# A change to a kernel

A Trainium2 kernel in Tile for eight cores. Each change is traced through the code before it is run; then its result is given, and at the end why.

## The inputs

From the reference program:

~~~python
D_MODEL = 1024
BATCH = 1
SEQ = 512
DEPTH = 2
N_MIXERS = 2
N_SSD_LAYERS = (DEPTH + 1) // 2
N_ATTN_LAYERS = DEPTH // 2
SSD_EXPAND = 2
SSD_D_INNER = SSD_EXPAND * D_MODEL
SSD_HEADDIM = 64
SSD_HEADS = SSD_D_INNER // SSD_HEADDIM
SSD_D_STATE = 128
SSD_GROUPS = 8
SSD_HPG = SSD_HEADS // SSD_GROUPS
SSD_CONV = 5
SSD_CHUNK = 128
SSD_GN = SSD_GROUPS * SSD_D_STATE
SSD_CONV_DIM = SSD_D_INNER + 2 * SSD_GN
SSD_IN_DIM = SSD_D_INNER + SSD_CONV_DIM + 2 * SSD_HEADS
ATTN_HEADS = 8
ATTN_HEAD_DIM = 64
ATTN_V_HEAD = 2 * ATTN_HEAD_DIM
ATTN_QK_DIM = ATTN_HEADS * 2 * ATTN_HEAD_DIM
ATTN_V_DIM = ATTN_HEADS * ATTN_V_HEAD
ATTN_IN_DIM = 2 * ATTN_QK_DIM + 2 * ATTN_V_DIM
Q_BLOCK = 128
REL_BUCKETS = 32
REL_MAX_DIST = 128
RMS_EPS = 1e-6
kernel_name = "bidir_hybrid_ssd_diffattn_trunk"
_drawn_inputs = setup_float32
def setup_float32(seed: int = 0) -> dict:
    key = jax.random.key(0)
    ks = jax.random.split(key, 20)
    f32 = jnp.float32
    nrm = lambda k, shape, scale: jax.random.normal(k, shape, f32) * scale
    NS, NA = N_SSD_LAYERS, N_ATTN_LAYERS
    x = jax.random.normal(ks[0], (BATCH, SEQ, D_MODEL), f32)
    norm_w = 1.0 + nrm(ks[1], (DEPTH, D_MODEL), 0.1)
    ssd_w_in = nrm(ks[2], (NS, D_MODEL, SSD_IN_DIM), D_MODEL ** -0.5)
    ssd_conv_w = nrm(ks[3], (NS, SSD_CONV, SSD_CONV_DIM), SSD_CONV ** -0.5)
    ssd_conv_b = nrm(ks[4], (NS, SSD_CONV_DIM), 0.02)
    dt0 = jnp.exp(jax.random.uniform(ks[5], (NS, 2, SSD_HEADS), f32)
                  * (math.log(0.1) - math.log(0.001)) + math.log(0.001))
    ssd_dt_bias = dt0 + jnp.log(-jnp.expm1(-dt0))
    ssd_a_log = jnp.log(jax.random.uniform(ks[6], (NS, 2, SSD_HEADS), f32, 1.0, 16.0))
    ssd_d = 1.0 + nrm(ks[7], (NS, SSD_HEADS), 0.1)
    ssd_norm_w = 1.0 + nrm(ks[8], (NS, SSD_D_INNER), 0.1)
    ssd_w_out = nrm(ks[9], (NS, SSD_D_INNER, D_MODEL), SSD_D_INNER ** -0.5)
    attn_w_in = nrm(ks[10], (NA, D_MODEL, ATTN_IN_DIM), D_MODEL ** -0.5)
    attn_q_norm = 1.0 + nrm(ks[11], (NA, ATTN_HEAD_DIM), 0.1)
    attn_k_norm = 1.0 + nrm(ks[12], (NA, ATTN_HEAD_DIM), 0.1)
    attn_lambda = nrm(ks[13], (NA, 4, ATTN_HEAD_DIM), 0.1)
    attn_subln = 1.0 + nrm(ks[14], (NA, ATTN_V_HEAD), 0.1)
    attn_w_out = nrm(ks[15], (NA, ATTN_V_DIM, D_MODEL), ATTN_V_DIM ** -0.5)
    rel_bias = nrm(ks[16], (REL_BUCKETS, ATTN_HEADS), 0.5)
    return {"x": x, "norm_w": norm_w,
            "ssd_w_in": ssd_w_in, "ssd_conv_w": ssd_conv_w, "ssd_conv_b": ssd_conv_b,
            "ssd_dt_bias": ssd_dt_bias, "ssd_a_log": ssd_a_log, "ssd_d": ssd_d,
            "ssd_norm_w": ssd_norm_w, "ssd_w_out": ssd_w_out,
            "attn_w_in": attn_w_in, "attn_q_norm": attn_q_norm, "attn_k_norm": attn_k_norm,
            "attn_lambda": attn_lambda, "attn_subln": attn_subln, "attn_w_out": attn_w_out,
            "rel_bias": rel_bias}
def setup_float32(seed=0):
    import zlib
    import numpy as np
    out = dict(_drawn_inputs(seed))
    spreads = {}
    factors = {'attn_q_norm': 3.129, 'attn_k_norm': 3.475, 'attn_lambda': 8.0}
    for name, (base, spread) in spreads.items():
        noise = np.random.default_rng([zlib.crc32(name.encode()), seed]).standard_normal(out[name].shape)
        drawn = base * np.exp(spread * noise) if base else spread * noise
        out[name] = __import__('jax').numpy.asarray(drawn.astype(out[name].dtype))
    for name, factor in factors.items():
        out[name] = (out[name] * factor).astype(out[name].dtype)
    return out
def setup_inputs():
    return {k: jnp.asarray(v).astype(jnp.bfloat16) for k, v in setup_float32(0).items()}
~~~

## The kernel

This version passes the check below. Parts that the changes do not touch are left out, as marked.

~~~python
import math
import ml_dtypes
import numpy as np
import concourse.bass as bass
from concourse import mybir
from concourse.kernels.custom_comms.operand import DstId, remote_transfer
from concourse.libnrt import PhysicalAddress
from concourse.replica_groups import get_dma_mask_from_physical, logical_to_physical_core_id
BF = mybir.dt.bfloat16
F32 = mybir.dt.float32
AF = mybir.ActivationFunctionType
OP = mybir.AluOpType
AX = mybir.AxisListType.X
ALL = ("core_a", "core_b", "hbm")
EPS = 1e-6
LAM_INIT = 0.8 - 0.6 * math.exp(-0.3)
def input_shard_spec():
    return {
        "ssd_dt_bias": (None, None, ALL),
        "ssd_a_log": (None, None, ALL),
        "ssd_d": (None, ALL),
        "rel_bias": (None, ALL),
    }
# ... lines 24 to 39 left out
    at = 0
# ... lines 41 to 45 left out
def _onehot():
    rel = np.arange(1024) - 511
    n = np.abs(rel)
    large = 8 + sum((n >= t).astype(np.int64) for t in (12, 16, 23, 32, 46, 64, 91))
    bucket = (rel > 0) * 16 + np.where(n < 8, n, large)
    oh = (np.arange(32)[:, None] == bucket[None, :]).astype(np.float32)
    return oh.astype(ml_dtypes.bfloat16)
def kernel(tc, ins, outs):
# ... lines 54 to 59 left out
    with (
# ... lines 61 to 63 left out
        tc.tile_pool(name="dr", bufs=1, space=bass.MemoryType.DRAM) as dr,
# ... lines 65 to 67 left out
    ):
        def S(shape, dt, name, tag=None):
            return sb.tile(shape, dt, name=name, tag=tag or name)
        def P(name, shape=(128, 512), dt=F32):
            return pp.tile(list(shape), dt, name=name, tag="bank")
        mm = nc.tensor.matmul
        V, A, G, T = nc.vector, nc.scalar, nc.gpsimd, nc.tensor
# ... lines 75 to 77 left out
        C = lambda n: cst[:, cc_[n] : cc_[n] + 128]
        ident = C("id")
# ... lines 80 to 84 left out
        G.dma_start(out=vra[:], in_=ins["norm_w"][:, :].rearrange("a (k n) -> (a k) n", n=128))
        G.dma_start(out=cst[:, 0:256], in_=cdram[:, 0:256])
# ... lines 87 to 118 left out
        G.dma_start(out=vr[22:24, :], in_=cb[0, bass.ds(pg_ * 256, 256)].rearrange("(b n) -> b n", b=2))
        G.dma_start(out=sm[:, 0:8], in_=ins["ssd_dt_bias"][0].flatten().partition_broadcast(128))
        G.dma_start(out=sm[:, 8:16], in_=ins["ssd_a_log"][0].flatten().partition_broadcast(128))
        G.dma_start(out=smd[:], in_=ins["ssd_d"][0].partition_broadcast(128))
# ... lines 123 to 145 left out
        awo = S([128, 8, 1024], BF, "awo")
        awod = ins["attn_w_out"][0].rearrange("(k p) n -> p k n", p=128)
        epst = S([128, 1], F32, "epst")
        V.memset(epst[:], EPS)
        A.preload_act_table_set("natural_log_exp_and_others")
        def rsq(dst, src, n, tmp):
            A.activation(tmp, src, AF.Ln, bias=epst[0 : tmp.shape[0], :], scale=1.0 / n)
            A.activation(dst, tmp, AF.Exp, scale=-0.5)
        def warm(n, pw=None):
            pw = pw or P("pw")
            for _ in range(n):
                mm(pw[:] if len(pw.shape) == 2 else pw[:].rearrange("p a b -> p (a b)"), wzero[:, 0:128], wzero[:], start=True, stop=True)
# ... lines 158 to 173 left out
        dD = S([128, 4, 128], BF, "dD")
        def mk_dg(eng, m):
            for j in range(5):
                row = j * 2 + m if m < 2 else 10 + j * 2 + (m - 2)
                eng.tensor_scalar(out=dg[:, m, j, :], in0=ident, scalar1=vt[:, row : row + 1],
                                  scalar2=None, op0=OP.mult)
        pX = [P(f"pX{m}") for m in range(4)]
        pdt, pdr = P("pdt", (128, 32)), P("pdr", (128, 4))
        def in_mm(m, k):
            lw = wzx[:, k, 1, m * 128 : m * 128 + 128] if m < 2 else wbc[:, k, m - 2, :]
            mm(pX[m][:], lw, xw[:, k], start=(k == 0), stop=(k == 7))
        def sumsq(k):
            for i in range(4):
                mm(pdr[:, i : i + 1], sq[:, k, i * 128 : i * 128 + 128], C("ones")[:, 0:1],
                   start=(k == 0 and i == 0), stop=(k == 7), skip_group_check=True)
# ... lines 189 to 207 left out
        rtt = S([128, 4], F32, "rtt")
        rsq(rt[:], pdr[:], 1024, rtt[:])
        aneg = S([128, 8], F32, "aneg")
        rdg = S([128, 2, 4, 128], BF, "rdg", "L")
# ... lines 212 to 214 left out
        V.tensor_tensor(out=rtl[:], in0=rt[:], in1=rth_[:], op=OP.subtract)
        for i in range(4):
            A.activation(rdg[:, 1, i], ident, AF.Copy, scale=rtl[:, i : i + 1])
            V.tensor_scalar(out=rdg[:, 0, i], in0=ident, scalar1=rt[:, i : i + 1], scalar2=None, op0=OP.mult)
        for k in range(4):
            in_mm(2, k)
# ... lines 221 to 234 left out
        V.tensor_copy(smf[:], sm[:])
        A.activation(aneg[:], smf[:, 8:16], AF.Exp)
        u = S([128, 4, 8], F32, "u")
        ua = S([128, 4, 8], F32, "ua")
        dt = S([128, 4, 8], F32, "dt")
        Ab = S([128, 4, 8], BF, "Ab")
        V.tensor_tensor(out=u[:], in0=pdt[:].rearrange("p (a b) -> p a b", a=4),
                        in1=rt[:].unsqueeze(2).to_broadcast([128, 4, 8]), op=OP.mult)
        V.tensor_tensor(out=u[:], in0=u[:], in1=smf[:, 0:8].unsqueeze(1).to_broadcast([128, 4, 8]), op=OP.add)
        V.tensor_scalar(out=aneg[:], in0=aneg[:], scalar1=-1.0, scalar2=None, op0=OP.mult)
        A.activation(ua[:], u[:], AF.Abs)
        A.activation(ua[:], ua[:], AF.Exp, scale=-1.0)
        A.activation(ua[:], ua[:], AF.Ln, bias=1.0)
        V.scalar_tensor_tensor(out=dt[:], in0=u[:], scalar=0.0, in1=ua[:], op0=OP.max, op1=OP.add)
        V.tensor_tensor(out=Ab[:], in0=dt[:], in1=aneg[:].unsqueeze(1).to_broadcast([128, 4, 8]), op=OP.mult)
        rbc = S([128, 512], F32, "rbc")
        A.copy(rbc[:].rearrange("p (a b) -> p a b", a=4), prb[:])
        V.tensor_tensor(out=xb[:, 0, 2:514], in0=pX[0][:], in1=rbc[:], op=OP.mult)
        V.tensor_tensor(out=xb[:, 1, 2:514], in0=pX[1][:], in1=rbc[:], op=OP.mult)
        V.tensor_tensor(out=xb[:, 2, 2:514], in0=pX[2][:], in1=rbc[:], op=OP.mult)
        V.tensor_tensor(out=xb[:, 3, 2:514], in0=pX[3][:], in1=rbc[:], op=OP.mult)
        V.tensor_scalar(out=rth[:], in0=rt[:], scalar1=0.5, scalar2=None, op0=OP.mult)
        V.tensor_copy(smdf[:], smd[:])
        pairs = [(0, c, e) for c in range(1, 4) for e in range(c)] + [
# ... lines 259 to 261 left out
        for n, (d, c, e) in enumerate(pairs):
            o = pe[:, n * 4 : n * 4 + 4]
            between = list(range(e + 1, c)) if d == 0 else list(range(c + 1, e))
            mm(o, C(f"v{d}"), Ab[:, e, d * 4 : d * 4 + 4], start=True, stop=(not between))
            for q, j in enumerate(between):
                mm(o, C("ones"), Ab[:, j, d * 4 : d * 4 + 4], start=False, stop=(q == len(between) - 1))
        for d in range(2):
            mm(pe[:, 48 + d * 16 : 64 + d * 16].rearrange("p (a b) -> p a b", a=4), C(f"u{d}"),
               Ab[:, :, d * 4 : d * 4 + 4], start=True, stop=True)
        wde = S([128, 12, 4], F32, "wde")
        A.activation(wde[:].rearrange("p a b -> p (a b)"), pe[:, 0:48], AF.Exp)
        ec = S([128, 2, 4, 4], F32, "ec")
        A.activation(ec[:].rearrange("p d a b -> p (d a b)"), pe[:, 48:80], AF.Exp)
        A.preload_act_table_set("silu_and_others")
        n0 = 0
# ... lines 277 to 280 left out
        Tt = S([128, 4, 2, 4, 128], BF, "Tt")
        def mk_T(eng, c, d):
            eng.tensor_tensor(out=Tt[:, c, d], in0=C(f"u{d}").unsqueeze(1).to_broadcast([128, 4, 128]),
                              in1=Ab[:, c, d * 4 : d * 4 + 4].unsqueeze(2).to_broadcast([128, 4, 128]), op=OP.mult)
        for c, d in ((0, 0), (0, 1), (1, 0), (2, 0), (3, 0)):
            mk_T(G, c, d)
        for h in range(4):
            G.tensor_scalar(out=dD[:, h, :], in0=ident, scalar1=smdf[:, h : h + 1], scalar2=None, op0=OP.mult)
        for c, d in ((1, 1), (2, 1), (3, 1)):
            mk_T(V, c, d)
        sT = S([128, 4, 512], BF, "sT")
        def conv(m):
            pc = P("pc")
            for j in range(5):
                mm(pc[:], dg[:, m, j], xb[:, m, j : j + 512], start=(j == 0), stop=(j == 4))
            bcol = 22 + m if m < 2 else 18 + m
            A.activation(sT[:, m], pc[:], AF.Silu, bias=vt[:, bcol : bcol + 1])
        xs = S([128, 4, 256], BF, "xs")
        Bt = S([128, 4, 128], BF, "Bt")
        def flip_tok(m, dst, eng=None):
            pt = P("pt", (128, 4, 128), BF)
            for c in range(4):
                T.transpose(pt[:, c], sT[:, m, c * 128 : c * 128 + 128], ident)
            if eng is A:
                A.copy(dst, pt[:])
            else:
                V.tensor_copy(dst, pt[:])
        BT, CT = sT[:, 2], sT[:, 3]
        pL = []
        def mk_pl(c):
            pl = P("pl", (128, 4, 128))
            mm(pl[:], C("v0"), Tt[:, c, 0], start=True, stop=False)
            mm(pl[:], C("v1"), Tt[:, c, 1], start=False, stop=True)
            pL.append(pl)
        conv(0)
        conv(1)
        flip_tok(0, xs[:, :, 0:128], A)
        conv(2)
        flip_tok(1, xs[:, :, 128:256], A)
        pvt_ = P("pvt_", (128, 19), BF)
        T.transpose(pvt_[:], vr2[:], ident[0:19, 0:19])
        V.tensor_copy(vt2[:], pvt_[:])
        sw = S([128, 1], F32, "sw")
        V.tensor_tensor(out=sw[:], in0=vt2[:, 16:17], in1=vt2[:, 17:18], op=OP.mult)
        V.tensor_scalar(out=sw[:], in0=sw[:], scalar1=0.125, scalar2=None, op0=OP.mult)
        sub = S([128, 1], F32, "sub")
        V.tensor_scalar(out=sub[:], in0=vt2[:, 18:19], scalar1=1.0 - LAM_INIT, scalar2=None, op0=OP.mult)
        lp = S([128, 2, 64], F32, "lp")
        l4 = lamr[:].rearrange("p (a b c) -> p a b c", a=2, b=2)
        V.tensor_tensor(out=lp[:], in0=l4[:, :, 0], in1=l4[:, :, 1], op=OP.mult)
        ls = S([128, 2], F32, "ls")
        V.reduce_sum(out=ls[:], in_=lp[:], axis=AX)
        xsh = xs[:].rearrange("p c (h q) -> p c h q", h=4)
        Xe = S([128, 12, 4, 64], BF, "Xe")
        def mk_Xe(eng, n):
            d, c, e = pairs[n]
            eng.tensor_tensor(out=Xe[:, n], in0=xsh[:, e],
                              in1=wde[:, n].unsqueeze(2).to_broadcast([128, 4, 64]), op=OP.mult)
        Xd = S([128, 4, 2, 4, 64], BF, "Xd")
        M = S([128, 4, 2, 4, 128], BF, "M", "sq")
# ... lines 341 to 343 left out
        L = S([128, 4, 4, 128], BF, "L")
# ... lines 345 to 352 left out
        def z_row(i):
            if i % 2 == 0:
                pz.append(P(f"pz{i // 2}"))
            for k in range(8):
                mm(pz[i // 2][:, i % 2 * 256 : i % 2 * 256 + 256], xw[:, k, i * 128 : i * 128 + 128],
                   wzx[:, k, 0, :], start=(k == 0), stop=(k == 7))
        def mk_Xd(c):
            V.tensor_tensor(out=Xd[:, c], in0=xsh[:, c].unsqueeze(1).to_broadcast([128, 2, 4, 64]),
                            in1=dt[:, c].rearrange("p (d h) -> p d h", d=2).unsqueeze(3).to_broadcast([128, 2, 4, 64]),
                            op=OP.mult)
        def mk_M(c):
            V.tensor_tensor(out=M[:, c], in0=L[:, c].unsqueeze(1).to_broadcast([128, 2, 4, 128]),
                            in1=Gm[:, c].unsqueeze(2).to_broadcast([128, 2, 4, 128]), op=OP.mult)
        def mk_zs(ip):
            for i in (ip * 2, ip * 2 + 1):
                A.activation(th[:, i], pz[ip][:, (i % 2) * 256 : (i % 2) * 256 + 256], AF.Tanh, scale=rth[:, i : i + 1])
            isl = slice(ip * 2, ip * 2 + 2)
            V.scalar_tensor_tensor(out=zs[:, isl].rearrange("p a b -> p (a b)"),
                                   in0=th[:, isl].rearrange("p a b -> p (a b)"), scalar=1.0, in1=pz[ip][:],
                                   op0=OP.add, op1=OP.mult)
        def mk_P(d, c):
            pst = P("pst", (128, 256))
            src = [(n, e) for n, (dd, c2, e) in enumerate(pairs) if dd == d and c2 == c]
            for q, (n, e) in enumerate(src):
                mm(pst[:], Bt[:, e], Xe[:, n].rearrange("p a b -> p (a b)"), start=(q == 0), stop=(q == len(src) - 1))
            A.copy(Pst[:, d, c], pst[:])
        def mk_Q(d, c):
            pq_ = P("pq_", (128, 256))
            mm(pq_[:], CT[:, c * 128 : c * 128 + 128], Pst[:, d, c], start=True, stop=True)
            V.tensor_tensor(out=Qs[:, d, c].rearrange("p (h q) -> p h q", h=4),
                            in0=pq_[:].rearrange("p (h q) -> p h q", h=4),
                            in1=ec[:, d, c].unsqueeze(2).to_broadcast([128, 4, 64]), op=OP.mult)
        def mk_y(c):
            py = P("py", (128, 256))
            dirs = [d for d in range(2) if (d, c) in targets]
            for h in range(4):
                o = py[:, h * 64 : h * 64 + 64]
                hs = slice(h * 64, h * 64 + 64)
                mm(o, dD[:, h], xs[:, c, hs], start=(h == 0), stop=False, skip_group_check=True)
            for h in range(4):
                o = py[:, h * 64 : h * 64 + 64]
                mm(o, M[:, c, 0, h], Xd[:, c, 0, h], start=False, stop=False, skip_group_check=True)
                mm(o, M[:, c, 1, h], Xd[:, c, 1, h], start=False, stop=False, skip_group_check=True)
            for d in dirs:
                mm(py[:], ident, Qs[:, d, c], start=False, stop=(d == dirs[-1]), skip_group_check=True)
            V.scalar_tensor_tensor(out=yg[:, c, 0:256], in0=py[:], scalar=rth[:, c : c + 1], in1=zs[:, c],
                                   op0=OP.mult, op1=OP.mult)
            A.activation(ysq[:], yg[:, c, 0:256], AF.Square, accum_out=yg[:, c, 256:258].bitcast(F32))
        yr = S([64, 8, 272], BF, "yr")
        with tc.collective(replica_groups=groups, shared_outs=[yr[:]], sems=1) as cc:
            (s1,) = cc.sems
            inc = 0
            def send_y(c):
                return cc.remote_dma_broadcast_einops(
                    yr[c * 16 : c * 16 + 16, :, 0:258].bitcast(F32), yg[:, c, 0:258].bitcast(F32), remote_sem=s1,
                    rearrange="R (S q) c -> S q R c")
            conv(3)
# ... lines 410 to 415 left out
            for c in range(4):
                cs = slice(c * 128, c * 128 + 128)
                mm(pg[:, cs], BT[:, cs], CT[:, cs], start=True, stop=True)
            for d in range(2):
                V.tensor_tensor(out=Gm[:, :, d], in0=pg[:].rearrange("p (a b) -> p a b", a=4),
# ... lines 421 to 424 left out
            for c in range(4):
                A.activation(L[:, c], pL[c][:], AF.Exp)
            A.activation(ls[:], ls[:], AF.Exp)
            mk_P(1, 0)
            mk_P(0, 1)
# ... lines 430 to 455 left out
            A.preload_act_table_set("natural_log_exp_and_others")
            nlam = S([128, 1], F32, "nlam")
            V.scalar_tensor_tensor(out=nlam[:], in0=ls[:, 1:2], scalar=-LAM_INIT, in1=ls[:, 0:1], op0=OP.add, op1=OP.subtract)
            mk_y(2)
            inc += send_y(2)
            mk_y(3)
            inc += send_y(3)
            vrow = S([1, 1024], BF, "vrow")
            for q in range(2):
                pvr = P("pvr", (1, 512))
                mm(pvr[:], rb[:], oh[:, q * 512 : q * 512 + 512], start=True, stop=True)
                A.copy(vrow[:, q * 512 : q * 512 + 512], pvr[:])
            vdr = dr.tile([1, 1024], BF, name="vdr")
            nc.sync.dma_start(out=vdr[:], in_=vrow[:])
            W = S([128, 896], BF, "W")
            va = vdr[:]
            nc.sync.dma_start(out=W[:], in_=bass.AP(va.tensor, va.offset, [[1, 128], [1, 896]]))
            for q in range(2):
                A.dma_start(out=awo[:, q * 2 : q * 2 + 2], in_=awod[:, q * 2 : q * 2 + 2])
            cc.wait_inc(s1, inc, acquire=[yr[:]])
        pieces = [(0, 3), (3, 6), (6, 8)]
        php = [P(f"ph{n}", (128, b - a, 64)) for n, (a, b) in enumerate(pieces)]
        for (a, b), pt in zip(pieces, php):
            for m in range(a, b):
                mm(pt[:, m - a], xo[:, m * 128 : m * 128 + 128], ident[0:64, 0:64], start=(m == a), stop=False,
                   skip_group_check=True)
        for k in range(0, 3):
            V.tensor_scalar(out=aw[:, k].rearrange("p a b -> p (a b)"), in0=aw[:, k].rearrange("p a b -> p (a b)"),
                            scalar1=vta[:, 8 + k : 9 + k], scalar2=None, op0=OP.mult)
        warm(3)
        ss2 = S([64, 1], F32, "ss2")
        V.reduce_sum(out=ss2[:], in_=yr[:, :, 256:258].bitcast(F32).rearrange("p r o -> p (r o)"), axis=AX)
        ss2t = S([64, 1], F32, "ss2t")
        warm(5)
        rsq(ss2[:], ss2[:], 2048, ss2t[:])
        D2 = S([64, 64], BF, "D2")
        V.tensor_scalar(out=D2[:], in0=ident[0:64, 0:64], scalar1=ss2[:], scalar2=None, op0=OP.mult)
        yT = S([128, 16, 64], BF, "yT")
        for hf in range(4):
            pyt = P("pyt", (128, 4, 64))
            for t in range(4):
                R = hf * 2 + t // 2
                mm(pyt[:, t], yr[:, R, (t % 2) * 128 : (t % 2) * 128 + 128], D2[:], start=True, stop=True)
            V.tensor_tensor(out=yT[:, hf * 4 : hf * 4 + 4], in0=pyt[:],
                            in1=vt2[:, hf * 4 : 4 + hf * 4].unsqueeze(2).to_broadcast([128, 4, 64]), op=OP.mult)
        def scale_aw(ks):
            for k in ks:
                V.tensor_scalar(out=aw[:, k].rearrange("p a b -> p (a b)"), in0=aw[:, k].rearrange("p a b -> p (a b)"),
                                scalar1=vta[:, 8 + k : 9 + k], scalar2=None, op0=OP.mult)
        scale_aw((3,))
        warm(1)
        hb = S([128, 8, 64], BF, "hb")
        hlo = S([128, 8, 64], BF, "hlo")
        sq3 = S([128, 8, 64], BF, "sq3")
        rg = S([128, 2, 64], F32, "rg")
        r3t = S([128, 64], F32, "r3t")
        hgs = [S([128, 8, b - a, 64], BF, f"hg{n}", t) for n, ((a, b), t) in enumerate(zip(pieces, ("xT", "wbc", "hg2")))]
        rgr = S([128, 8, 2, 64], F32, "rgr")
        with tc.collective(replica_groups=groups, shared_outs=[h[:] for h in hgs] + [rgr[:]], sems=4) as cc:
            sR = cc.sems[3]
            incs = []
            for n, (a, b) in enumerate(pieces):
                for t0 in (0, 4, 8, 12):
                    for m in range(a, b):
                        for t in range(t0, t0 + 4):
                            mm(php[n][:, m - a], wo[:, t, m * 128 : m * 128 + 128], yT[:, t], start=False,
                               stop=(t == 15), skip_group_check=True)
                V.tensor_copy(hb[:, a:b], php[n][:])
                A.activation(sq3[:, a:b], php[n][:], AF.Square)
                incs.append(cc.remote_dma_broadcast_einops(
                    hgs[n][:], hb[:, a:b], remote_sem=cc.sems[n], repeat="R p k c -> S p R k c"))
                scale_aw(((4, 5), (6, 7), ())[n])
            pm3 = P("pm3", (128, 64))
            for t in range(6):
                mm(pm3[:], C("ones"), sq3[:, t], start=(t == 0), stop=False)
            nat = lambda ap: ap.rearrange("p r (i q) -> p i r q", i=4)
            def hgk(k):
                n = [n for n, (a, b) in enumerate(pieces) if a <= k < b][0]
                return nat(hgs[n][:, :, k - pieces[n][0]])
            pq, pk, pz_, pv = P("pq"), P("pk"), P("pz_"), P("pv")
            def qkv(o, t, ks):
                for k in ks:
                    mm(o[:], aw[:, k, t], hgk(k), start=(k == 0), stop=(k == 7))
            cc.wait_inc(cc.sems[0], incs[0], acquire=[hgs[0][:]])
            qkv(pk, 1, range(0, 2))
            for t in range(6, 8):
                mm(pm3[:], C("ones"), sq3[:, t], start=False, stop=(t == 7))
            qkv(pk, 1, range(2, 3))
            rsq(rg[:, 0], pm3[:], 1024, r3t[:])
            V.tensor_scalar(out=rg[:, 1], in0=pm3[:], scalar1=EPS / 1024, scalar2=EPS * EPS, op0=OP.mult, op1=OP.add)
            incs.append(cc.remote_dma_broadcast_einops(rgr[:], rg[:], remote_sem=sR, repeat="R p k c -> S p R k c"))
            for sem, inc_, buf in list(zip(cc.sems, incs, (*hgs, rgr)))[1:]:
                cc.wait_inc(sem, inc_, acquire=[buf[:]])
        fr = S([64, 8, 1024], BF, "fr", "wo")
        for (a, b), pt in zip(pieces, php):
            V.tensor_tensor(out=hlo[:, a:b], in0=pt[:], in1=hb[:, a:b], op=OP.subtract)
        for q in range(2, 4):
            A.dma_start(out=awo[:, q * 2 : q * 2 + 2], in_=awod[:, q * 2 : q * 2 + 2])
        s4 = [S([128, 512], BF, f"s4{t}") for t in range(2)]
        r4 = [S([128, 512], F32, f"r4{t}", ("Tt", "wzx")[t]) for t in range(2)]
        r4t = [S([128, 512], F32, f"r4t{t}", ("dg", "Xe")[t]) for t in range(2)]
        gb = S([128, 4, 8, 16], BF, "gb")
        r3n = S([128, 4, 8, 16], F32, "r3n")
        r3f = r3n[:].rearrange("p i r q -> p (i r q)")
        qn = S([128, 2, 512], BF, "qn")
        pm4 = [P("pm4q"), P("pm4k")]
        V.tensor_copy(gb[:], nat(rgr[:, :, 1]))
        V.tensor_copy(r3n[:], nat(rgr[:, :, 0]))
        first, rest = slice(0, 128), slice(128, 512)
        def pm4_g(t):
            mm(pm4[t][:], ident, gb[:].rearrange("p i r q -> p (i r q)"), start=True, stop=False,
               skip_group_check=True)
        def pm4_s(t, cs):
            mm(pm4[t][:, cs], C("blk"), s4[t][:, cs], start=False, stop=True, skip_group_check=True)
        def sq4(t, cs, src):
            A.activation(s4[t][:, cs], src[:, cs], AF.Square, scale=0.125)
        def r4_ln(t, cs):
            A.activation(r4t[t][:, cs], pm4[t][:, cs], AF.Ln)
        def r4_exp(t, cs):
            A.activation(r4[t][:, cs], r4t[t][:, cs], AF.Exp, scale=-0.5)
        full = slice(0, 512)
        qkv(pq, 0, range(*pieces[0]))
        qkv(pk, 1, range(*pieces[1]))
        qkv(pk, 1, range(*pieces[2]))
        sq4(1, full, pk)
        qkv(pq, 0, range(*pieces[1]))
        pm4_g(1)
        pm4_s(1, full)
        qkv(pq, 0, range(*pieces[2]))
        r4_ln(1, full)
        sq4(0, first, pq)
        r4_exp(1, full)
        pm4_g(0)
        pm4_s(0, first)
        r4_ln(0, first)
        r4_exp(0, first)
        sq4(0, rest, pq)
        qkv(pz_, 3, range(0, 2))
        pm4_s(0, rest)
        r4_ln(0, rest)
        r4_exp(0, rest)
        qkv(pz_, 3, range(2, 4))
        V.tensor_tensor(out=qn[:, 1], in0=pk[:], in1=r4[1][:], op=OP.mult)
        def qn_q(cs):
            V.scalar_tensor_tensor(out=qn[:, 0, cs], in0=pq[:, cs], scalar=sw[:], in1=r4[0][:, cs], op0=OP.mult, op1=OP.mult)
        qn_q(slice(0, 128))
        vb = S([128, 4, 128], BF, "vb")
        zr = S([128, 512], BF, "zr", "zs")
        vT = S([128, 512], BF, "vT", "rbc")
        zt = S([128, 512], F32, "zt", "Xd")
        ze = S([128, 512], F32, "ze", "rtmp")
        zc = S([128, 512], BF, "zc", "xs")
        zo = S([128, 512], BF, "zo", "th")
        zg = S([128, 4, 128], BF, "zg")
        og = S([128, 4, 128], BF, "og")
        orr = [S([32, 8, 128], BF, f"orr{h}") for h in range(2)]
        pob = {}
        psc, nms, sums, prs, pats, pos, ats = {}, {}, {}, {}, {}, {}, {}
        def score_bias(i):
            nms[i] = S([128, 2], F32, f"nm{i}")
            sums[i] = S([128, 2], F32, f"ssum{i}")
            prs[i] = S([128, 2, 512], BF, f"pr{i}", ("xw", "sq", "xb", "Pst")[i])
            for t in range(2):
                psc[i, t] = P("psc")
                mm(psc[i, t][:], C("flip"), W[:, 384 - 128 * i : 896 - 128 * i], start=True, stop=False)
        def score_qk(i):
            for t in range(2):
                ts = slice(t * 64, t * 64 + 64)
                mm(psc[i, t][:], qn[ts, 0, i * 128 : i * 128 + 128], qn[ts, 1], start=False, stop=True)
        def scores(i):
            score_bias(i)
            score_qk(i)
        def mx(i, t):
            V.reduce_max(out=nms[i][:, t : t + 1], in_=psc[i, t][:], axis=AX, negate=True)
        def ex(i, t):
            A.activation(prs[i][:, t], psc[i, t][:], AF.Exp, bias=nms[i][:, t : t + 1], accum_out=sums[i][:, t : t + 1])
        dds = {}
        def dd_(i):
            dds[i] = S([128, 2, 128], BF, f"dd{i}")
            ci = S([128, 2], F32, f"ci{i}")
            V.reciprocal(ci[:], sums[i][:])
            V.tensor_scalar(out=dds[i][:, 0], in0=ident, scalar1=ci[:, 0:1], scalar2=None, op0=OP.mult)
            V.tensor_scalar(out=dds[i][:, 1], in0=ident, scalar1=ci[:, 1:2], scalar2=nlam[:], op0=OP.mult, op1=OP.mult)
        def pat_(i):
            if i not in pats:
                pats[i] = P("pat", (128, 4, 128))
            for kb in range(4):
                for t in range(2):
                    mm(pats[i][:, kb], prs[i][:, t, kb * 128 : kb * 128 + 128], dds[i][:, t], start=(t == 0), stop=(t == 1))
        def at_(i, eng):
            ats[i] = wk.tile([128, 4, 128], BF, name="at")
            if eng is None:
                A.copy(ats[i][:, 0:2], pats[i][:, 0:2])
                V.tensor_copy(ats[i][:, 2:4], pats[i][:, 2:4])
            elif eng is A:
                A.copy(ats[i][:], pats[i][:])
            else:
                V.tensor_copy(ats[i][:], pats[i][:])
        def po_(i):
            if i // 2 not in pob:
                pob[i // 2] = P("po", (128, 2, 128))
            pos[i] = pob[i // 2][:, i % 2]
            for kb in range(4):
                mm(pos[i], ats[i][:, kb], vb[:, kb], start=(kb == 0), stop=(kb == 3))
        ross = {}
        def osq_(i):
            osq = wk.tile([128, 128], F32, name="osq")
            if i // 2 not in ross:
                ross[i // 2] = S([128, 2], F32, f"oss{i // 2}")
            A.activation(osq[:], pos[i], AF.Square, accum_out=ross[i // 2][:, i % 2 : i % 2 + 1])
        def ro_(h):
            rsq(ross[h][:], ross[h][:], 128, ross[h][:])
        def og_(i):
            V.scalar_tensor_tensor(out=og[:, i], in0=pos[i], scalar=ross[i // 2][:, i % 2 : i % 2 + 1], in1=zg[:, i], op0=OP.mult, op1=OP.mult)
# ... lines 670 to 672 left out
        with tc.collective(replica_groups=groups, shared_outs=shared, sems=6) as cc:
            so, sf = cc.sems[0:2], cc.sems[2:6]
            def send_o(i):
                return cc.remote_dma_broadcast_einops(
                    orr[i // 2][i % 2 * 16 : i % 2 * 16 + 16], og[:, i], remote_sem=so[i // 2], rearrange="R (S q) c -> S q R c")
            pfs = {}
            def pf_init(h):
                pfs[h] = P("pf", (128, 256))
                for g in range(4):
                    for m in range(2):
                        for q, src in enumerate((hb, hlo)):
                            mm(pfs[h][g * 32 : g * 32 + 32, m * 128 : m * 128 + 128],
                               src[:, g * 2 + m, h * 32 : h * 32 + 32], ident, start=(m == 0 and q == 0),
                               stop=False, skip_group_check=True)
            def proj_t(h):
                pot = P("pot", (128, 8, 32), BF)
                for t in range(8):
                    T.transpose(pot[:, t], orr[h][:, t], ident[0:32, 0:32])
                V.tensor_scalar(out=oTs[h][:], in0=pot[:], scalar1=sub[:], scalar2=None, op0=OP.mult)
            def proj_m(h):
                for t in range(8):
                    for g in range(4):
                        mm(pfs[h][g * 32 : g * 32 + 32, :], oTs[h][:, t],
                           awo[:, t, g * 256 : g * 256 + 256], start=False, stop=(t == 7), skip_group_check=True)
                V.tensor_copy(fins[h][:], pfs[h][:])
            def own_f(h):
                for g in range(4):
                    V.tensor_copy(fr[h * 32 : h * 32 + 32, 0, g * 256 : g * 256 + 256], fins[h][g * 32 : g * 32 + 32, :])
            def send_f(h):
                for arm in tc.SwitchCoreId([mybir.EngineType.Pool], n=128):
# ... lines 703 to 712 left out
                    for i in range(2):
                        c = h * 2 + i
                        if rank:
                            bits = [b for b in range(16) if mine >> b & 1]
                            per = len(bits) // 4
                            quarter = [sum(1 << b for b in bits[g * per : g * per + per]) for g in range(4)]
                            cc.remote_dma_fused([
                                remote_transfer(
                                    dst_ids=[DstId(rid=dst.rid, pnc=dst.pnc)], dma_engine_mask=quarter[g], remote_sem=sf[c].sem,
                                    src=fins[h][g * 32 + i * 16 : g * 32 + i * 16 + 16, :],
                                    dst=fr[c * 16 : c * 16 + 16, rank, g * 256 : g * 256 + 256],
                                ) for g in range(4)
                            ])
                        else:
                            cc.wait_inc(sf[c], total, acquire=[fr[c * 16 : c * 16 + 16, 1:8]])
            def store(h):
                for arm in tc.SwitchCoreId([mybir.EngineType.SP], n=128):
                    if arm.logical % 8 == 0:
                        for i in (h * 2, h * 2 + 1):
                            nc.sync.dma_start(
                                out=out[0, i * 128 : i * 128 + 128, :].rearrange("(r q) c -> q r c", q=16),
                                in_=fr[i * 16 : i * 16 + 16],
                            )
            score_bias(0)
            score_qk(0)
            qkv(pz_, 3, range(4, 8))
            score_bias(1)
            qkv(pv, 2, range(0, 1))
            mx(0, 0)
            ex(0, 0)
            A.copy(zr[:], pz_[:])
            G.tensor_tensor(out=zt[:], in0=zr[:], in1=r3f, op=OP.mult)
            G.tensor_scalar(out=zc[:], in0=zt[:], scalar1=-40.0, scalar2=None, op0=OP.max)
            qn_q(slice(128, 512))
            mx(0, 1)
            score_qk(1)
            ex(0, 1)
            qkv(pv, 2, range(1, 8))
            mx(1, 0)
            ex(1, 0)
            mx(1, 1)
            ex(1, 1)
            A.activation(ze[:], zc[:], AF.Exp, scale=-1.0)
            pats[0] = P("pat", (128, 4, 128))
            pob[0] = P("po", (128, 2, 128))
            scores(2)
            dd_(0)
            pat_(0)
            V.tensor_tensor(out=vT[:], in0=pv[:], in1=r3f, op=OP.mult)
            pvt2 = P("pvt2", (128, 4, 128), BF)
            for i in range(4):
                T.transpose(pvt2[:, i], vT[:, i * 128 : i * 128 + 128], ident)
            scores(3)
            mx(2, 0)
            at_(0, A)
            ex(2, 0)
            V.tensor_copy(vb[:], pvt2[:])
            dd_(1)
            po_(0)
            pat_(1)
            mx(2, 1)
            A.activation(ze[:], ze[:], AF.Ln, bias=1.0)
            ex(2, 1)
            A.activation(ze[:], ze[:], AF.Exp, scale=-1.0)
            G.tensor_tensor(out=zo[:], in0=zt[:], in1=ze[:], op=OP.mult)
            mx(3, 0)
            ex(3, 0)
            mx(3, 1)
            ex(3, 1)
            at_(1, V)
            dd_(2)
            pats[2] = P("pat", (128, 4, 128))
            warm(3, pats[2])
            po_(1)
            pat_(2)
            pzt = P("pzt", (128, 4, 128), BF)
            for i in range(4):
                T.transpose(pzt[:, i], zo[:, i * 128 : i * 128 + 128], ident)
            dd_(3)
            at_(2, A)
            pats[3] = P("pat", (128, 4, 128))
            warm(1, pats[3])
            pat_(3)
            po_(2)
            osq_(0)
            osq_(1)
            ro_(0)
            V.tensor_copy(zg[:], pzt[:])
            at_(3, V)
            og_(0)
            inca = send_o(0)
            og_(1)
            inca += send_o(1)
            osq_(2)
            pf_init(0)
            pf_init(1)
            po_(3)
            cc.wait_inc(so[0], inca, acquire=[orr[0][:]])
            proj_t(0)
            osq_(3)
            ro_(1)
            og_(2)
            incb = send_o(2)
            og_(3)
            incb += send_o(3)
            cc.wait_inc(so[1], incb, acquire=[orr[1][:]])
            proj_m(0)
            send_f(0)
            warm(1)
            proj_t(1)
            own_f(0)
            store(0)
            proj_m(1)
            send_f(1)
            own_f(1)
            store(1)
~~~

## The check

Each version is built for the chip and then run in the instruction-level simulator with its race detector on. The run must end, and the outputs must be finite and agree with the reference within bounds. A version can fail by a data race, a semaphore race, a deadlock, NaN or inf, wrong values, a read of memory that it has not written, or a refusal by the build. The simulator fills memory that was never written with NaN and refuses most reads of bytes that still belong to an earlier tile. Tile gives a tile its slot at its first write; tiles of one tag take their slots in the order in which the code first writes them, while other ready work may be reordered; a deadlock over slots is found when the kernel is built.

## Change 1, to the kernel above

~~~diff
--- before.py
+++ after.py
@@ -470,8 +470,6 @@
             W = S([128, 896], BF, "W")
             va = vdr[:]
             nc.sync.dma_start(out=W[:], in_=bass.AP(va.tensor, va.offset, [[1, 128], [1, 896]]))
-            for q in range(2):
-                A.dma_start(out=awo[:, q * 2 : q * 2 + 2], in_=awod[:, q * 2 : q * 2 + 2])
             cc.wait_inc(s1, inc, acquire=[yr[:]])
         pieces = [(0, 3), (3, 6), (6, 8)]
         php = [P(f"ph{n}", (128, b - a, 64)) for n, (a, b) in enumerate(pieces)]
@@ -507,10 +505,11 @@
         hb = S([128, 8, 64], BF, "hb")
         hlo = S([128, 8, 64], BF, "hlo")
         sq3 = S([128, 8, 64], BF, "sq3")
-        rg = S([128, 2, 64], F32, "rg")
+        rg = S([128, 96], F32, "rg")
+        rg0, rg1 = rg[:, 0:64], rg[:, 64:96].bitcast(BF)
         r3t = S([128, 64], F32, "r3t")
         hgs = [S([128, 8, b - a, 64], BF, f"hg{n}", t) for n, ((a, b), t) in enumerate(zip(pieces, ("xT", "wbc", "hg2")))]
-        rgr = S([128, 8, 2, 64], F32, "rgr")
+        rgr = S([128, 8, 96], F32, "rgr")
         with tc.collective(replica_groups=groups, shared_outs=[h[:] for h in hgs] + [rgr[:]], sems=4) as cc:
             sR = cc.sems[3]
             incs = []
@@ -541,70 +540,66 @@
             for t in range(6, 8):
                 mm(pm3[:], C("ones"), sq3[:, t], start=False, stop=(t == 7))
             qkv(pk, 1, range(2, 3))
-            rsq(rg[:, 0], pm3[:], 1024, r3t[:])
-            V.tensor_scalar(out=rg[:, 1], in0=pm3[:], scalar1=EPS / 1024, scalar2=EPS * EPS, op0=OP.mult, op1=OP.add)
-            incs.append(cc.remote_dma_broadcast_einops(rgr[:], rg[:], remote_sem=sR, repeat="R p k c -> S p R k c"))
+            rsq(rg0, pm3[:], 1024, r3t[:])
+            V.tensor_scalar(out=rg1, in0=pm3[:], scalar1=EPS / 1024, scalar2=EPS * EPS, op0=OP.mult, op1=OP.add)
+            incs.append(cc.remote_dma_broadcast_einops(rgr[:], rg[:], remote_sem=sR, repeat="R p c -> S p R c"))
             for sem, inc_, buf in list(zip(cc.sems, incs, (*hgs, rgr)))[1:]:
                 cc.wait_inc(sem, inc_, acquire=[buf[:]])
         fr = S([64, 8, 1024], BF, "fr", "wo")
         for (a, b), pt in zip(pieces, php):
             V.tensor_tensor(out=hlo[:, a:b], in0=pt[:], in1=hb[:, a:b], op=OP.subtract)
-        for q in range(2, 4):
+        for q in range(4):
             A.dma_start(out=awo[:, q * 2 : q * 2 + 2], in_=awod[:, q * 2 : q * 2 + 2])
         s4 = [S([128, 512], BF, f"s4{t}") for t in range(2)]
         r4 = [S([128, 512], F32, f"r4{t}", ("Tt", "wzx")[t]) for t in range(2)]
         r4t = [S([128, 512], F32, f"r4t{t}", ("dg", "Xe")[t]) for t in range(2)]
-        gb = S([128, 4, 8, 16], BF, "gb")
-        r3n = S([128, 4, 8, 16], F32, "r3n")
-        r3f = r3n[:].rearrange("p i r q -> p (i r q)")
+        pqs = S([128, 512], F32, "pqs", "L")
+        r3n = nat(rgr[:, :, 0:64])
+        gb = nat(rgr[:, :, 64:96].bitcast(BF))
+        v4 = lambda ap: ap.rearrange("p (i r q) -> p i r q", i=4, r=8)
         qn = S([128, 2, 512], BF, "qn")
+        first, rest, full = slice(0, 128), slice(128, 512), slice(0, 512)
+        def sq_q(cs):
+            A.activation(s4[0][:, cs], pq[:, cs], AF.Square, scale=0.125)
         pm4 = [P("pm4q"), P("pm4k")]
-        V.tensor_copy(gb[:], nat(rgr[:, :, 1]))
-        V.tensor_copy(r3n[:], nat(rgr[:, :, 0]))
-        first, rest = slice(0, 128), slice(128, 512)
-        def pm4_g(t):
-            mm(pm4[t][:], ident, gb[:].rearrange("p i r q -> p (i r q)"), start=True, stop=False,
-               skip_group_check=True)
         def pm4_s(t, cs):
             mm(pm4[t][:, cs], C("blk"), s4[t][:, cs], start=False, stop=True, skip_group_check=True)
-        def sq4(t, cs, src):
-            A.activation(s4[t][:, cs], src[:, cs], AF.Square, scale=0.125)
         def r4_ln(t, cs):
             A.activation(r4t[t][:, cs], pm4[t][:, cs], AF.Ln)
         def r4_exp(t, cs):
             A.activation(r4[t][:, cs], r4t[t][:, cs], AF.Exp, scale=-0.5)
-        full = slice(0, 512)
         qkv(pq, 0, range(*pieces[0]))
         qkv(pk, 1, range(*pieces[1]))
         qkv(pk, 1, range(*pieces[2]))
-        sq4(1, full, pk)
+        A.activation(s4[1][:], pk[:], AF.Square, scale=0.125)
         qkv(pq, 0, range(*pieces[1]))
-        pm4_g(1)
+        mm(v4(pm4[1][:]), ident, gb, start=True, stop=False, skip_group_check=True)
         pm4_s(1, full)
+        r4_ln(1, full)
+        r4_exp(1, full)
         qkv(pq, 0, range(*pieces[2]))
-        r4_ln(1, full)
-        sq4(0, first, pq)
-        r4_exp(1, full)
-        pm4_g(0)
+        sq_q(first)
+        mm(v4(pm4[0][:]), ident, gb, start=True, stop=False, skip_group_check=True)
         pm4_s(0, first)
         r4_ln(0, first)
         r4_exp(0, first)
-        sq4(0, rest, pq)
-        qkv(pz_, 3, range(0, 2))
+        sq_q(rest)
         pm4_s(0, rest)
         r4_ln(0, rest)
+        A.copy(pqs[:, rest], pq[:, rest])
         r4_exp(0, rest)
-        qkv(pz_, 3, range(2, 4))
-        V.tensor_tensor(out=qn[:, 1], in0=pk[:], in1=r4[1][:], op=OP.mult)
-        def qn_q(cs):
-            V.scalar_tensor_tensor(out=qn[:, 0, cs], in0=pq[:, cs], scalar=sw[:], in1=r4[0][:, cs], op0=OP.mult, op1=OP.mult)
-        qn_q(slice(0, 128))
+        V.scalar_tensor_tensor(out=qn[:, 1], in0=pk[:], scalar=sw[:], in1=r4[1][:], op0=OP.mult, op1=OP.mult)
+        V.tensor_tensor(out=qn[:, 0, first], in0=pq[:, first], in1=r4[0][:, first], op=OP.mult)
+        G.tensor_tensor(out=qn[:, 0, rest], in0=pqs[:, rest], in1=r4[0][:, rest], op=OP.mult)
+        qkv(pz_, 3, range(0, 4))
         vb = S([128, 4, 128], BF, "vb")
         zr = S([128, 512], BF, "zr", "zs")
         vT = S([128, 512], BF, "vT", "rbc")
         zt = S([128, 512], F32, "zt", "Xd")
         ze = S([128, 512], F32, "ze", "rtmp")
-        zc = S([128, 512], BF, "zc", "xs")
+        zc = S([128, 512], F32, "zc", "xs")
+        c40 = S([128, 1], F32, "c40")
+        G.memset(c40[:], 40.0)
         zo = S([128, 512], BF, "zo", "th")
         zg = S([128, 4, 128], BF, "zg")
         og = S([128, 4, 128], BF, "og")
@@ -630,10 +625,15 @@
         def ex(i, t):
             A.activation(prs[i][:, t], psc[i, t][:], AF.Exp, bias=nms[i][:, t : t + 1], accum_out=sums[i][:, t : t + 1])
         dds = {}
-        def dd_(i):
+        def dd_(i, eng):
             dds[i] = S([128, 2, 128], BF, f"dd{i}")
             ci = S([128, 2], F32, f"ci{i}")
             V.reciprocal(ci[:], sums[i][:])
+            if eng is A:
+                V.tensor_tensor(out=ci[:, 1:2], in0=ci[:, 1:2], in1=nlam[:], op=OP.mult)
+                for t in range(2):
+                    A.mul(dds[i][:, t], ident, ci[:, t : t + 1])
+                return
             V.tensor_scalar(out=dds[i][:, 0], in0=ident, scalar1=ci[:, 0:1], scalar2=None, op0=OP.mult)
             V.tensor_scalar(out=dds[i][:, 1], in0=ident, scalar1=ci[:, 1:2], scalar2=nlam[:], op0=OP.mult, op1=OP.mult)
         def pat_(i):
@@ -735,81 +735,75 @@
                             )
             score_bias(0)
             score_qk(0)
-            qkv(pz_, 3, range(4, 8))
+            mx(0, 0)
+            mx(0, 1)
+            ex(0, 0)
+            ex(0, 1)
             score_bias(1)
-            qkv(pv, 2, range(0, 1))
-            mx(0, 0)
-            ex(0, 0)
+            qkv(pz_, 3, range(4, 6))
+            score_qk(1)
+            qkv(pz_, 3, range(6, 8))
+            mx(1, 0)
+            mx(1, 1)
+            ex(1, 0)
             A.copy(zr[:], pz_[:])
-            G.tensor_tensor(out=zt[:], in0=zr[:], in1=r3f, op=OP.mult)
-            G.tensor_scalar(out=zc[:], in0=zt[:], scalar1=-40.0, scalar2=None, op0=OP.max)
-            qn_q(slice(128, 512))
-            mx(0, 1)
-            score_qk(1)
-            ex(0, 1)
-            qkv(pv, 2, range(1, 8))
-            mx(1, 0)
-            ex(1, 0)
-            mx(1, 1)
+            G.tensor_tensor(out=v4(zt[:]), in0=v4(zr[:]), in1=r3n, op=OP.mult)
             ex(1, 1)
-            A.activation(ze[:], zc[:], AF.Exp, scale=-1.0)
-            pats[0] = P("pat", (128, 4, 128))
-            pob[0] = P("po", (128, 2, 128))
             scores(2)
-            dd_(0)
+            mx(2, 0)
+            dd_(0, A)
+            mx(2, 1)
+            ex(2, 0)
+            A.activation(zc[:], zt[:], AF.Relu, bias=c40[:])
+            ex(2, 1)
+            qkv(pv, 2, range(0, 4))
+            scores(3)
             pat_(0)
-            V.tensor_tensor(out=vT[:], in0=pv[:], in1=r3f, op=OP.mult)
+            mx(3, 0)
+            dd_(1, A)
+            A.activation(ze[:], zc[:], AF.Exp, bias=c40[:], scale=-1.0)
+            ex(3, 0)
+            mx(3, 1)
+            ex(3, 1)
+            qkv(pv, 2, range(4, 8))
+            V.tensor_tensor(out=v4(vT[:]), in0=v4(pv[:]), in1=r3n, op=OP.mult)
+            A.activation(ze[:], ze[:], AF.Ln, bias=1.0)
+            A.activation(ze[:], ze[:], AF.Exp, scale=-1.0)
+            G.tensor_tensor(out=zo[:], in0=zt[:], in1=ze[:], op=OP.mult)
+            at_(0, A)
+            pat_(1)
             pvt2 = P("pvt2", (128, 4, 128), BF)
             for i in range(4):
                 T.transpose(pvt2[:, i], vT[:, i * 128 : i * 128 + 128], ident)
-            scores(3)
-            mx(2, 0)
-            at_(0, A)
-            ex(2, 0)
+            dd_(2, V)
             V.tensor_copy(vb[:], pvt2[:])
-            dd_(1)
+            at_(1, A)
+            pat_(2)
+            dd_(3, V)
             po_(0)
-            pat_(1)
-            mx(2, 1)
-            A.activation(ze[:], ze[:], AF.Ln, bias=1.0)
-            ex(2, 1)
-            A.activation(ze[:], ze[:], AF.Exp, scale=-1.0)
-            G.tensor_tensor(out=zo[:], in0=zt[:], in1=ze[:], op=OP.mult)
-            mx(3, 0)
-            ex(3, 0)
-            mx(3, 1)
-            ex(3, 1)
-            at_(1, V)
-            dd_(2)
-            pats[2] = P("pat", (128, 4, 128))
-            warm(3, pats[2])
+            at_(2, A)
+            pat_(3)
             po_(1)
-            pat_(2)
+            osq_(0)
+            osq_(1)
+            at_(3, V)
+            ro_(0)
+            po_(2)
             pzt = P("pzt", (128, 4, 128), BF)
             for i in range(4):
                 T.transpose(pzt[:, i], zo[:, i * 128 : i * 128 + 128], ident)
-            dd_(3)
-            at_(2, A)
-            pats[3] = P("pat", (128, 4, 128))
-            warm(1, pats[3])
-            pat_(3)
-            po_(2)
-            osq_(0)
-            osq_(1)
-            ro_(0)
             V.tensor_copy(zg[:], pzt[:])
-            at_(3, V)
+            po_(3)
             og_(0)
             inca = send_o(0)
             og_(1)
             inca += send_o(1)
             osq_(2)
+            osq_(3)
             pf_init(0)
             pf_init(1)
-            po_(3)
             cc.wait_inc(so[0], inca, acquire=[orr[0][:]])
             proj_t(0)
-            osq_(3)
             ro_(1)
             og_(2)
             incb = send_o(2)
~~~

### Trace

**Step 1. Hunks in order.**
- Collective 1: the two `awo` loads (quarters 0 and 1) leave; a later loop issues all four.
- `rg` goes from [128,2,64] to [128,96] F32 with views `rg0` and `rg1` (bf16 bitcast); `rgr` goes from [128,8,2,64] to [128,8,96].
- The send takes `repeat="R p c -> S p R c"`.
- `gb` and `r3n` become views of `rgr`; `pqs` is new under tag "L".
- `sw` moves from q to k; `qn[:,0,rest]` moves to GpSimd.
- `zc` becomes F32 under tag "xs"; `c40` is new; the clamp becomes Relu on ScalarE.
- `dd_` gains a ScalarE branch.
- The attention schedule is reordered: banks under tag "bank", `wk` tile "at", and the order of `po_`, `pf_init` and `osq_`.

**Step 2. `awo`.** Does every quarter get written before `proj_m` reads it? `for q in range(4)` covers k pairs 0-1, 2-3, 4-5 and 6-7. All eight are written, and `proj_m` comes much later. No other printed line reads `awo`. The removed loads carried no semaphore that `cc.wait_inc(s1, inc, ...)` counts, since `inc` sums only `send_y` results.

**Step 3. Packing of `rg`.** `rg[:, 64:96].bitcast(BF)` is 32 words, so 64 bf16, starting at byte 256 and aligned. `rsq(rg0, pm3[:], ...)` writes bytes 0-255 and `V.tensor_scalar(out=rg1...)` writes bytes 256-383. All 384 bytes are written before the send. The destination is 8 x 96 F32 per partition, with rank R landing at word 96R. Source "p c" is [128,96], and destination "p R c" is [128,8,96], so they agree. The value was rounded to bf16 before as well, by `V.tensor_copy(gb...)`, so precision stays. ScalarE and VectorE both read `pm3`, and Tile serializes two engines on one bank of a tensor.

**Step 4. Reading through `nat`.** `rgr[:, :, 64:96].bitcast(BF)` is [128,8,64] with a rank step of 192 bf16. `nat` gives [128,4,8,16] with steps 16, 192, 1. That is three free dims inside one partition row, with last element 7*192+128+63=1535, the end of the 3072-byte row. `r3n` has steps 16, 96, 1. `hgk` already feeds matmuls a moving operand of that form. `v4(pm4[1][:])` is [128,4,8,16] over 512 contiguous columns, one bank, in order i, r, q; column 128i+16r+q matches the layout of pk. The `wait_inc` on `sR` acquires `rgr[:]` before the first read. The reads of `rgr` now extend into the third collective, but its only remote writes were waited for.

**Step 5. Accumulation in `pm4`.** For t=0, the start=True matmul writes all 512 columns. Then `pm4_s(0, first)` adds 0-127, Ln reads them, and `pm4_s(0, rest)` adds 128-511. No second start intervenes, so the bits of columns 128-511 are still set and the add works. For t=1 the pair is start then full add. Both are correct.

**Step 6. q and k products.** Does moving `sw` alter the scores? The score sums over partition p of q[p]*k[p], and `sw` is per partition, so `sw[p]` may sit on either factor. `qn[:,1]` takes it once; the q parts do not take it. `pqs[:, rest]` is written by `A.copy` before GpSimd reads exactly `rest`, and column range `first` of `pqs` is never read. GpSimd touches `pqs`, `r4[0]` and `qn`, all SBUF. `score_qk(0)` reads q columns 0-127, written by VectorE; i=1..3 read 128-511, written by GpSimd. Tile orders both. Tag "L": L needs 4096 bytes, `pqs` 2048, and L's last printed reader `mk_M` belongs to collective 1.

**Step 7. The gate clamp.** zc = max(zt+40, 0), then Exp(-zc+40) = exp(-max(zt,-40)), the old quantity. zt+40 in F32 loses about 4e-6, smaller than the old bf16 rounding. The upper end is exp(40)=2.4e17, finite, as before. `c40` is memset before either reader. The Trainium skill's ScalarE page lists relu among the fillers of every table set, so the active set holds it. `zc` is 2048 bytes and `xs` was 4*256*2=2048. `zt` is F32, fully written through `v4`.

**Step 8. `dd_` on ScalarE.** `ci[:,1:2]` is multiplied by `nlam` in place after the reciprocal, then `A.mul(dds[i][:, t], ident, ci[:, t : t + 1])` scales the identity rows. This equals the two-op form. A [128,1] scale is legal for ScalarE (`AF.Copy, scale=rtl[...]` uses one); that `A.mul` accepts it is not printed, a small residual. Calls are 0 and 1 with A, 2 and 3 with V, all with two arguments.

**Step 9. Banks.** With eight banks, can a first write wait on something later? Ahead of `pz_`: ph0-2, pm3, pk, pq, pm4k, pm4q make eight. `pz_` needs one; ph0-2 are freed by the `hlo` subtracts and pm3 by the rg lines, all earlier in code. Before `score_bias(0)`, pm4k, pm4q, pk and pq have had their last readers. psc(0) and psc(1) plus pz_ make 5. At `scores(2)`, `ex(0,*)`, `ex(1,*)` and the `zr` copy are earlier, so psc(2) is nearly alone. Then pv, with psc(3) after `ex(2,1)`: 3 live. pat0, pat1, pvt2, pat2, po, pat3, second po and pzt follow, all but the two po freed by earlier `at_`, `vb`, `zg` copies; at most about five are live. pf x2, pot and two po make 5. No slot cycle arises.

**Step 10. "at" tiles.** The new order is at0, at1, po0, at2, po1, at3, po2, po3, where the old order alternated at and po. The depth of `wk` is left out. With two slots, at2 waits for po0 and at3 for po1, both earlier. Would one slot hang? at1 on ScalarE would wait for po0. On TensorE, po0 stands behind pat1, pvt2's transposes and pat2. pat2 needs `dd_(2, V)`, `prs[2]` and a bank, none of which needs at1. The transposes need `vT`, from VectorE. So po0 runs, and the same holds for at2 behind po1: pat3 needs dd3 from VectorE. at3 waits for po2, whose at2 is ready. Even then there is no cycle.

**Step 11. Shared po banks.** po_1's start clears the bits of bank pob[0] after po_0's group has closed; the data stay. po_2 and po_3 are likewise sequential. `osq_(2)` and `osq_(3)` now follow po_3, and `ro_(1)` follows both. `zg` is copied before `og_(0)`.

**Step 12. Coverage and stale names.** pz_ gets k=0-3, 4-5, 6-7; pv gets 0-3, 4-7; pk and pq get all eight. The removed names `r3f`, `qn_q`, `sq4`, `pm4_g` have no printed use left. The lines defining `oTs`, `fins` and `shared` are left out. Space shrinks: gb 1024, r3n 2048 and 1024 of rgr go, with only `c40` added.

**Step 13. Weighing.** No fault was found. The riskiest new access is the bitcast strided read of `rgr` feeding the pm4 matmul and the gate and value products, closed by `cc.wait_inc(sem, inc_, acquire=[buf[:]])` and the full 384-byte write of `rg`. The residual doubts are builder acceptance of the F32-to-bf16 bitcast view and of `A.mul` with a pointer. A pass is forecast.

Verdict before the run: it passes the check (chance of passing: 87 in 100).

### Result

The version passed the check.

## Why change 1 passed

A near version was refused by the build:

~~~text
AssertionError: scalar_tensor_tensor: in0 and in1 cannot both be in PSUM; an instruction reads at most one non-scalar input from PSUM (copy one to SBUF first)
~~~

From that version to this one:

~~~diff
--- before.py
+++ after.py
@@ -561,5 +561,5 @@
         first, rest, full = slice(0, 128), slice(128, 512), slice(0, 512)
         def sq_q(cs):
-            V.scalar_tensor_tensor(out=s4[0][:, cs], in0=pq[:, cs], scalar=1.0 / 64, in1=pq[:, cs], op0=OP.mult, op1=OP.mult)
+            A.activation(s4[0][:, cs], pq[:, cs], AF.Square, scale=0.125)
         pm4 = [P("pm4q"), P("pm4k")]
         def pm4_s(t, cs):
~~~

The easiest place to break was the new `sq_q`. It squares `pq`, a PSUM bank, for the pm4 sums. The passing line is `A.activation(s4[0][:, cs], pq[:, cs], AF.Square, scale=0.125)`: one tensor input, on ScalarE, and 0.125 squared is the same 1/64. The near version wrote `V.scalar_tensor_tensor(out=s4[0][:, cs], in0=pq[:, cs], scalar=1.0 / 64, in1=pq[:, cs], ...)`. Both tensor inputs are in PSUM, and the build refused it: "in0 and in1 cannot both be in PSUM". The PSUM page of the Trainium skill gives the same limit for VectorE, and says that the chip reads the second such input as zeros without an error.

The other new two-input operations keep to one PSUM operand. `qn[:, 1]` takes `pk` with `r4[1]` in SBUF, `qn[:, 0, first]` takes `pq` with `r4[0]`, and `vT` takes `pv` with `r3n`, a view of `rgr` in SBUF. GpSimd cannot touch PSUM, so `A.copy(pqs[:, rest], pq[:, rest])` puts its share of q in SBUF first.

The packed exchange holds because `rg0` and `rg1` together write all 96 words before the send, and `cc.wait_inc(sem, inc_, acquire=[buf[:]])` makes this core's later reads of `rgr` wait for the count.

The trace in hindsight. The forecast was right. Steps 3, 4 and 6 carry it: full write of `rg`, strides of `rgr` and where `sw` sits. The trace checked GpSimd's operands but never counted PSUM inputs per VectorE instruction, the rule that refused the near version.

Step 9's last count is one too high in code order. The first po bank has its last reader in `og_(1)`, before `pf_init(0)`, so two pf, one pot and one po make 4 live banks, not 5. The conclusion stands, since both numbers are below eight. Its count of eight banks ahead of `pz_` is right. Step 13 is loose where it calls the read of `rgr` for the gate and value products bitcast: `r3n` is a plain F32 view, and only `gb` is bitcast.

The depth of `wk` is not printed, and step 10 argued the case of one slot as well as of two. Step 12 left open the unprinted definitions of `oTs`, `fins` and `shared`. The pass settles the doubts over the bf16 bitcast view and `A.mul` with a [128,1] scale.

To carry over. When a change rewrites squares or products of matmul results, count the tensor inputs of each VectorE instruction that lie in PSUM (at most one), and check that any share given to GpSimd is copied to SBUF first.
